# Start of the first projection pair: unit order, half-unit load and split, and an early warm-up instruction on the scalar engine

A Trainium2 kernel in raw Bass, reviewed for correctness before it was run.

## The reference

~~~python
import math
import jax, jax.numpy as jnp
from jax import lax
import numpy as np
D_MODEL = 2048
BATCH = 1
SEQ = 512
DEPTH = 1
DEC_BATCH = 8
DEC_SEQ = 1
PAST_LEN = 256
PAGE_SIZE = 128
HEAD_DIM = 64
N_HEADS = 16
D_ATTN = N_HEADS * HEAD_DIM
D_CONV = D_MODEL - D_ATTN
CONV_W = 3
DIL_STEPS = 128
DILATIONS = (1, 4, 16)
WINDOWS = tuple(DIL_STEPS * d for d in DILATIONS)
W_MAX = max(WINDOWS)
N_BUCKETS = 32
MAX_EXACT = N_BUCKETS // 2
MAX_DIST = W_MAX
D_FF = ((8 * D_MODEL + 2) // 3 + 255) // 256 * 256
D_PLE = 256
EPS = 1e-6
SPLITS = [D_ATTN, 2 * D_ATTN, 3 * D_ATTN, 3 * D_ATTN + D_CONV, 3 * D_ATTN + 2 * D_CONV]
D_IN = 3 * D_ATTN + 3 * D_CONV
kernel_name = "hymba_dilated_swa_shortconv_step"
def rms_norm(x, g):
    xf = x.astype(jnp.float32)
    y = xf * lax.rsqrt(jnp.mean(xf * xf, axis=-1, keepdims=True) + EPS)
    return (y * g.astype(jnp.float32)).astype(x.dtype)
def t5_bucket(dist):
    n = np.asarray(dist, np.int32)
    nf = np.maximum(n, 1).astype(np.float32)
    large = MAX_EXACT + (np.log(nf / MAX_EXACT) / np.float32(math.log(MAX_DIST / MAX_EXACT))
                         * (N_BUCKETS - MAX_EXACT)).astype(np.int32)
    large = np.minimum(large, N_BUCKETS - 1)
    return np.where(n < MAX_EXACT, n, large).astype(np.int32)
def merge_dilations(outs, maxes, dens):
    m_all = functools_max(maxes)
    ws = [den * jnp.exp(m - m_all) for m, den in zip(maxes, dens)]
    total = sum(ws)
    return sum(w[..., None] * o for w, o in zip(ws, outs)) / total[..., None]
def functools_max(arrs):
    out = arrs[0]
    for a in arrs[1:]:
        out = jnp.maximum(out, a)
    return out
def dilated_attention_prompt(q, k, v, rel_bias):
    B, S = q.shape[:2]
    span = max(DILATIONS) * DIL_STEPS
    Tp = -(-S // span) * span
    pad = ((0, 0), (0, Tp - S), (0, 0), (0, 0))
    qp, kp, vp = jnp.pad(q, pad), jnp.pad(k, pad), jnp.pad(v, pad)
    scale = HEAD_DIM ** -0.5
    qi = np.arange(DIL_STEPS)[:, None]
    kj = np.arange(2 * DIL_STEPS)[None, :]
    steps = DIL_STEPS + qi - kj
    band = (steps >= 0) & (steps <= DIL_STEPS)
    outs, maxes, dens = [], [], []
    for d in DILATIONS:
        L = Tp // d
        nb = L // DIL_STEPS
        def to_blocks(a):
            return a.reshape(B, L, d, N_HEADS, HEAD_DIM).transpose(0, 2, 1, 3, 4).reshape(
                B, d, nb, DIL_STEPS, N_HEADS, HEAD_DIM)
        def with_prev(a):
            prev = jnp.pad(a[:, :, :-1], ((0, 0), (0, 0), (1, 0), (0, 0), (0, 0), (0, 0)))
            return jnp.concatenate([prev, a], axis=3)
        def from_blocks(a):
            rest = a.shape[4:]
            return a.reshape(B, d, L, *rest).swapaxes(1, 2).reshape(B, Tp, *rest)
        qb = to_blocks(qp)
        kk = with_prev(to_blocks(kp))
        vv = with_prev(to_blocks(vp))
        bias = rel_bias[t5_bucket(d * np.clip(steps, 0, DIL_STEPS))]
        bias = jnp.transpose(bias, (2, 0, 1)).astype(jnp.float32)
        blk = np.arange(nb)[:, None, None]
        valid = band[None] & ((blk > 0) | (kj[None] >= DIL_STEPS))
        s = jnp.einsum('brnqhd,brnkhd->brnhqk', qb, kk,
                       preferred_element_type=jnp.float32) * scale + bias
        s = jnp.where(valid[None, None, :, None], s, -jnp.inf)
        m = jnp.max(s, axis=-1)
        e = jnp.exp(s - m[..., None])
        den = jnp.sum(e, axis=-1)
        o = jnp.einsum('brnhqk,brnkhd->brnqhd', e, vv.astype(jnp.float32))
        o = o / jnp.moveaxis(den, -1, -2)[..., None]
        outs.append(from_blocks(o)[:, :S])
        maxes.append(from_blocks(jnp.moveaxis(m, -1, -2))[:, :S])
        dens.append(from_blocks(jnp.moveaxis(den, -1, -2))[:, :S])
    return merge_dilations(outs, maxes, dens)
def dilated_attention_sample(q, k_new, v_new, cache_k, cache_v, rel_bias):
    S = q.shape[1]
    Lb = cache_k.shape[1]
    scale = HEAD_DIM ** -0.5
    j = np.arange(DIL_STEPS + 1)
    outs, maxes, dens = [], [], []
    for d in DILATIONS:
        idx = Lb + np.arange(S)[:, None] - d * j[None, :]
        valid = idx >= 0
        from_cache = (idx < Lb)[None, :, :, None, None]
        ci = np.clip(idx, 0, Lb - 1)
        ni = np.clip(idx - Lb, 0, S - 1)
        kg = jnp.where(from_cache, cache_k[:, ci], k_new[:, ni])
        vg = jnp.where(from_cache, cache_v[:, ci], v_new[:, ni])
        bias = rel_bias[t5_bucket(d * j)].T.astype(jnp.float32)
        s = jnp.einsum('bshd,bsjhd->bshj', q, kg,
                       preferred_element_type=jnp.float32) * scale + bias
        s = jnp.where(valid[None, :, None, :], s, -jnp.inf)
        m = jnp.max(s, axis=-1)
        e = jnp.exp(s - m[..., None])
        den = jnp.sum(e, axis=-1)
        o = jnp.einsum('bshj,bsjhd->bshd', e, vg.astype(jnp.float32)) / den[..., None]
        outs.append(o)
        maxes.append(m)
        dens.append(den)
    return merge_dilations(outs, maxes, dens)
def short_conv(u, buf, w):
    S = u.shape[1]
    up = jnp.concatenate([buf, u], axis=1)
    y = sum(w[t] * up[:, t:t + S] for t in range(CONV_W))
    return y, up[:, -(CONV_W - 1):]
def mix_inputs(x, g_mix, w_in, q_norm, k_norm):
    n = rms_norm(x, g_mix)
    proj = n @ w_in
    q, k, v, hc, bc, cc = jnp.split(proj, SPLITS, axis=-1)
    hs = x.shape[:2] + (N_HEADS, HEAD_DIM)
    q = rms_norm(q.reshape(hs), q_norm)
    k = rms_norm(k.reshape(hs), k_norm)
    v = v.reshape(hs)
    return q, k, v, cc * hc, bc
def mix_output(attn, conv, g_attn_out, g_conv_out, w_out):
    a = attn.reshape(attn.shape[:2] + (D_ATTN,))
    cat = jnp.concatenate([rms_norm(a, g_attn_out), rms_norm(conv, g_conv_out)], axis=-1)
    return cat @ w_out
def channel_and_ple(h, p, g_ffn, w_gate, w_up, w_down, g_ple, w_ple_gate, w_ple_proj):
    n = rms_norm(h, g_ffn)
    h = h + (jax.nn.silu(n @ w_gate) * (n @ w_up)) @ w_down
    gate = jax.nn.sigmoid(rms_norm(h, g_ple) @ w_ple_gate)
    return h + gate * (p @ w_ple_proj)
def setup_inputs(seed: int = 0) -> dict:
    key = jax.random.key(seed)
    ks = jax.random.split(key, 24)
    f32 = jnp.float32
    nrm = lambda k, shape, s=1.0: jax.random.normal(k, shape, f32) * s
    gain = lambda k, shape: 1.0 + 0.05 * jax.random.normal(k, shape, f32)
    L_buf = min(W_MAX, PAST_LEN)
    return {
        "x_prompt": nrm(ks[0], (BATCH, SEQ, D_MODEL)),
        "x_sample": nrm(ks[1], (DEC_BATCH, DEC_SEQ, D_MODEL)),
        "p_prompt": nrm(ks[2], (DEPTH, BATCH, SEQ, D_PLE)),
        "p_sample": nrm(ks[3], (DEPTH, DEC_BATCH, DEC_SEQ, D_PLE)),
        "cache_k": nrm(ks[4], (DEPTH, DEC_BATCH, L_buf, N_HEADS, HEAD_DIM)),
        "cache_v": nrm(ks[5], (DEPTH, DEC_BATCH, L_buf, N_HEADS, HEAD_DIM)),
        "state_conv": nrm(ks[6], (DEPTH, DEC_BATCH, CONV_W - 1, D_CONV)),
        "rel_bias": nrm(ks[7], (N_BUCKETS, N_HEADS), 0.5),
        "g_mix": gain(ks[8], (DEPTH, D_MODEL)),
        "w_in": nrm(ks[9], (DEPTH, D_MODEL, D_IN), D_MODEL ** -0.5),
        "q_norm": gain(ks[10], (DEPTH, HEAD_DIM)),
        "k_norm": gain(ks[11], (DEPTH, HEAD_DIM)),
        "conv_w": nrm(ks[12], (DEPTH, CONV_W, D_CONV), CONV_W ** -0.5),
        "g_attn_out": gain(ks[13], (DEPTH, D_ATTN)),
        "g_conv_out": gain(ks[14], (DEPTH, D_CONV)),
        "w_out": nrm(ks[15], (DEPTH, D_ATTN + D_CONV, D_MODEL), (D_ATTN + D_CONV) ** -0.5),
        "g_ffn": gain(ks[16], (DEPTH, D_MODEL)),
        "w_gate": nrm(ks[17], (DEPTH, D_MODEL, D_FF), D_MODEL ** -0.5),
        "w_up": nrm(ks[18], (DEPTH, D_MODEL, D_FF), D_MODEL ** -0.5),
        "w_down": nrm(ks[19], (DEPTH, D_FF, D_MODEL), D_FF ** -0.5),
        "g_ple": gain(ks[20], (DEPTH, D_MODEL)),
        "w_ple_gate": nrm(ks[21], (DEPTH, D_MODEL, D_MODEL), D_MODEL ** -0.5),
        "w_ple_proj": nrm(ks[22], (DEPTH, D_PLE, D_MODEL), D_PLE ** -0.5),
    }
def reference(x_prompt, x_sample, p_prompt, p_sample, cache_k, cache_v, state_conv,
              rel_bias, g_mix, w_in, q_norm, k_norm, conv_w, g_attn_out, g_conv_out, w_out,
              g_ffn, w_gate, w_up, w_down, g_ple, w_ple_gate, w_ple_proj):
    hp, hs = x_prompt, x_sample
    S = x_prompt.shape[1]
    kw = min(W_MAX, S)
    kp_l, vp_l, cp_l, ks_l, vs_l, cs_l = [], [], [], [], [], []
    for i in range(DEPTH):
        q, k, v, u, bc = mix_inputs(hp, g_mix[i], w_in[i], q_norm[i], k_norm[i])
        attn = dilated_attention_prompt(q, k, v, rel_bias).astype(hp.dtype)
        buf0 = jnp.zeros((hp.shape[0], CONV_W - 1, D_CONV), u.dtype)
        cy, c_new = short_conv(u, buf0, conv_w[i])
        hp = hp + mix_output(attn, bc * cy, g_attn_out[i], g_conv_out[i], w_out[i])
        hp = channel_and_ple(hp, p_prompt[i], g_ffn[i], w_gate[i], w_up[i], w_down[i],
                             g_ple[i], w_ple_gate[i], w_ple_proj[i])
        kp_l.append(k[:, S - kw:])
        vp_l.append(v[:, S - kw:])
        cp_l.append(c_new)
        q, k, v, u, bc = mix_inputs(hs, g_mix[i], w_in[i], q_norm[i], k_norm[i])
        attn = dilated_attention_sample(q, k, v, cache_k[i], cache_v[i], rel_bias).astype(hs.dtype)
        cy, c_new = short_conv(u, state_conv[i].astype(u.dtype), conv_w[i])
        hs = hs + mix_output(attn, bc * cy, g_attn_out[i], g_conv_out[i], w_out[i])
        hs = channel_and_ple(hs, p_sample[i], g_ffn[i], w_gate[i], w_up[i], w_down[i],
                             g_ple[i], w_ple_gate[i], w_ple_proj[i])
        ks_l.append(k)
        vs_l.append(v)
        cs_l.append(c_new)
    k_prompt = jnp.stack(kp_l)
    v_prompt = jnp.stack(vp_l)
    conv_prompt = jnp.stack(cp_l)
    k_sample = jnp.stack(ks_l)
    v_sample = jnp.stack(vs_l)
    conv_sample = jnp.stack(cs_l)
    return (hp, hs, k_prompt, v_prompt, conv_prompt, k_sample, v_sample, conv_sample)
_drawn_inputs = setup_inputs
def setup_inputs(seed=0):
    import zlib
    import numpy as np
    out = dict(_drawn_inputs(seed))
    spreads = {}
    factors = {'g_ple': 21.502}
    for name, (base, spread) in spreads.items():
        noise = np.random.default_rng([zlib.crc32(name.encode()), seed]).standard_normal(out[name].shape)
        drawn = base * np.exp(spread * noise) if base else spread * noise
        out[name] = __import__('jax').numpy.asarray(drawn.astype(out[name].dtype))
    for name, factor in factors.items():
        out[name] = (out[name] * factor).astype(out[name].dtype)
    return out
~~~

## The kernel before

This version passed the check below.

Parts that the change does not touch are left out, as marked.

~~~python
from contextlib import ExitStack
import numpy as np
import concourse.bass as bass
from concourse import mybir
F32 = mybir.dt.float32
F32R = mybir.dt.float32r
ALU = mybir.AluOpType
ACT = mybir.ActivationFunctionType
X = mybir.AxisListType.X
P = 128
D_MODEL, SEQ, DEC, PAST = 2048, 512, 8, 256
HEADS, HD = 16, 64
D_ATTN = HEADS * HD
D_CONV = D_MODEL - D_ATTN
D_FF, D_PLE = 5632, 256
BUCKETS, MAX_EXACT, MAX_DIST = 32, 16, 2048
DIL_STEPS, DILATIONS = 128, (1, 4, 16)
EPS = 1e-6
MASKED = -1e30
T = SEQ + DEC
HALF = T // 2
KT = D_MODEL // P
KA = D_ATTN // P
KC = D_CONV // P
QB = SEQ // P
KU = 8
UNIT = KU * P
RAW, HILO = 2, 4
KP2 = KT // 2
EARLY = KP2 // 2
FT = D_FF // P
PAIRS = FT
TURN = 4
DOWN = ((4,), (7, 7), (8, 7), (6, 5))
CHUNKS = len(DOWN)
KCACHE = PAST // P
KP = D_PLE // P
BIAS_W = 640
ROW_W = PAST + 1
V_, K_, Q_, H_, C_, B_ = 2 * D_ATTN, D_ATTN, 0, 3 * D_ATTN, 3 * D_ATTN + 2 * D_CONV, 3 * D_ATTN + D_CONV
KINDS = (V_, K_, Q_, H_, C_, B_)
PAIR_UNITS = 2 * len(KINDS)
U_CONV = KA * PAIR_UNITS
U_ATTN = U_CONV + KT
U_G = U_ATTN + KT
G_UNITS = 7 * PAIRS
U_D = U_G + G_UNITS
U_CHUNK = [U_D + KT * sum(len(d) for d in DOWN[:c]) for c in range(CHUNKS)]
U_PLE = U_D + KT * sum(len(d) for d in DOWN)
F_CHUNK = [sum(sum(d) for d in DOWN[:c]) for c in range(CHUNKS + 1)]
PT = 4
U_GATE = U_PLE + KT // PT
T_CONV = KA * len(KINDS)
T_ATTN = T_CONV + KT
T_D = T_ATTN + KT
T_PLE = T_D + CHUNKS * KT
T_GATE = T_PLE + KT
ROWS = dict(mix=0, ffn=KT, ple=2 * KT, attn=3 * KT, conv=3 * KT + KA, taps=3 * KT + KA + KC)
ROWS["q"] = ROWS["taps"] + 3 * KC
ROWS["k"] = ROWS["q"] + 1
N_ROWS = ROWS["k"] + 1
SQ_X = 0
SQ_CONV = SQ_X + 2 * (KC + KA - 1)
SQ_ATTN = SQ_X + 2 * (KC + KA)
SQ_FFN = SQ_ATTN
SQ_PLE = SQ_FFN + 2 * KT
N_X, N_CONV, N_ATTN, N_FFN, N_PLE = range(1, 6)
CONSTANTS = 13
PIECES = 8
XP = KT // PIECES
START_SPLITS = (1, 8)
X_SQUARES = (range(0, 4), range(4, 8), range(8, 12), range(12, KT))
X_OF = (0, 3, 1, 4, 5, 6, 2)
Z_, X_, Y_, W_ = (0, 0), (0, 1), (1, 0), (1, 1)
BANK_OF = (Z_, X_, Z_, Y_, W_, X_, Y_)
def bucket_table():
    dist = SEQ - 1 - np.arange(BIAS_W)
    n = np.maximum(dist, 1)
    large = MAX_EXACT + (np.log(n.astype(np.float32) / MAX_EXACT)
                         / np.float32(np.log(MAX_DIST / MAX_EXACT)) * (BUCKETS - MAX_EXACT)).astype(np.int32)
    bucket = np.where(dist < MAX_EXACT, dist, np.minimum(large, BUCKETS - 1))
    count = sum(((dist >= 0) & (dist % d == 0) & (dist <= d * DIL_STEPS)).astype(int) for d in DILATIONS)
    table = np.zeros((BUCKETS + 1, BIAS_W), np.float32)
    for x in range(BIAS_W):
        if count[x]:
            table[bucket[x], x] = 1.0
# ... lines 87 to 90 left out
class Span:
    def __init__(self, first, per=0, turn=0):
        assert first % HILO == 0 and per % HILO == 0
        self.first, self.per, self.turn = first, per, turn
    def count(self, u):
        return self.turn * self.per + (self.first + u + 1)
    def landed(self, u):
        first = self.first - G_UNITS if self.first >= U_D else self.first
        return self.turn * (16 * self.per // RAW) + 16 * ((first + u) // RAW + 1)
def build(nc, cache_k, cache_v, state_conv, rel_bias, w_in, w_out, w_down, w_ple_gate, w_gate, w_up,
          w_ple_proj, x_tiles, p_tiles, old_state, gains, table,
          y_tiles, k_tiles, v_tiles, u_tail, old_passed):
    bias_dram = nc.dram_tensor("bias_dram", (HEADS, BIAS_W), F32, kind="Internal").ap()
    skew_dram = nc.dram_tensor("skew_dram", (HEADS, P, SEQ), F32, kind="Internal").ap()
    row_dram = nc.dram_tensor("row_dram", (KA, DEC, 2, ROW_W), F32, kind="Internal").ap()
    h_dram = nc.dram_tensor("h_dram", (P, KT, T), F32, kind="Internal").ap()
    f_dram = nc.dram_tensor("f_dram", (P, FT, 2, T), F32, kind="Internal").ap()
    ctx = ExitStack()
    def sem(name):
        return ctx.enter_context(nc.semaphore(name))
    def sb(name, shape, dt=F32, scope=None):
        return (scope or ctx).enter_context(nc.sbuf_tensor(name, shape, dt))
# ... lines 113 to 199 left out
    t_odd = tmp[:, 0:2, :].rearrange("p a t -> p (a t)").rearrange("p (n h) -> p n h", h=HALF)
    def halves(tile):
        return tile.rearrange("p (h t) -> p h t", h=2)
    third = (halves(acc_attn), halves(rstd[:, :]))
# ... lines 204 to 213 left out
    def block_22(n):
        return blocks[:, 3 + n % 2, :]
    def mixed(t):
        return (slots_c if t < KT // 2 else slots_a)[:, t % (KT // 2), :, :]
    def f_slot(c, n):
# ... lines 219 to 233 left out
    acc = ctx.enter_context(nc.psum_tensor("acc", [P, 2, 2, 512], F32))
    aux = ctx.enter_context(nc.psum_tensor("aux", [P, 4, 512], F32))
    BANK_S, BANK_D, BANK_T, BANK_O = range(4)
    def bank(at):
        return acc[:, at[0], at[1], 0:HALF]
    def pair_of(tile):
        return tile.rearrange("p n (h t) -> p n h t", h=2)
    def first_down(m):
        return (spare, spare_low, acc_of(0), acc_of(1))[m]
    def first_to(u):
        return aux[:, BANK_T, 0:HALF] if u == 2 else bank(BANK_OF[u])
    def acc_of(slot):
        return acc[:, slot, :, 0:HALF]
    spare, spare_low = aux[:, BANK_T:BANK_O + 1, 0:HALF], aux[:, BANK_S:BANK_D + 1, 0:HALF]
    aux_sum = (aux.rearrange("p b f -> p (b f)")[:, 0:2 * (1024 - HALF)]
               .rearrange("p (h t) -> p h t", h=2)[:, :, 0:HALF])
    landed = [sem(f"unit_landed{i}") for i in range(RAW)]
    s_whi = sem("weights_hi_written")
    s_wlo = sem("weights_split")
    s_unit = sem("unit_multiplied")
    s_read = sem("product_read")
    s_x = sem("operand_tile_split")
    s_xhi = sem("operand_hi_written")
    l_table, l_state = sem("table_landed"), sem("state_landed")
    l_x = [sem(f"x_tiles_landed{g}") for g in range(PIECES)]
    l_gains = sem("gains_landed")
    s_const, s_table, s_bias = sem("constants"), sem("bias_gathered"), sem("bias_rows")
    s_xsq, s_xadd, s_vkq = sem("x_squared"), sem("x_squares_added"), sem("first_vkq_scaled")
    d_bias, d_skew, d_rows = sem("bias_stored"), sem("skew_stored"), sem("row_bias_stored")
    d_state = sem("old_state_passed_on")
    s_sq, s_ssq, s_root, s_inv = sem("squared"), sem("heads_summed"), sem("root_ready"), sem("inverse_ready")
    s_qk, s_cols = sem("qk_normed"), sem("sample_cols")
    s_qkhi, s_khi2, s_qk2 = sem("qk_hi"), sem("k_hi_doubled"), sem("qk_split")
    s_nat, s_vhi, s_v2 = sem("v_transposed"), sem("v_hi"), sem("v_split")
    s_u, s_tap, s_conv = sem("u_ready"), sem("conv_tap"), sem("conv_ready")
    s_ident, s_sqs, s_zero, s_pad = (sem("identity_cleared"), sem("squares_step"), sem("squares_cleared"),
                                     sem("u_padded"))
    d_v, d_k, d_u = sem("v_stored"), sem("k_stored"), sem("u_tail_stored")
    l_skew = sem("skew_landed")
    s_score, s_biased, s_nmax, s_exp = sem("scores"), sem("biased"), sem("row_max_negated"), sem("exponentials")
    s_rden, s_prob, s_pt, s_pthi, s_pt2, s_pv, s_o = (sem("row_sum_inverted"), sem("probabilities"),
                                                      sem("probs_transposed"), sem("probs_hi"), sem("probs_split"),
# ... lines 276 to 309 left out
                                                sem("last_half_times_p"), sem("last_half_added"))
    d_y = sem("y_stored")
    s_freed, s_passed = sem("sync_waits_passed"), sem("pool_waits_passed")
    FIRST = Span(0)
    block = ctx.enter_context(nc.Block())
    @block.sync
    def _(sp):
        def load(at, u, w, k0, nk, tile, width=P):
            if not (at.first + u < RAW):
                sp.wait_ge(s_wlo, at.count(u) - RAW)
                sp.sem_inc(s_freed, 1)
            sp.dma_start(wraw[:, u % RAW, 0:nk * width],
                         w[bass.ds(tile, 1), :, k0 * width:(k0 + nk) * width].squeeze(0)).then_inc(landed[u % RAW], 16)
        def load_x(g):
            sp.dma_start(hid[:, g * XP:(g + 1) * XP, :], x_tiles[:, g * XP:(g + 1) * XP, :]).then_inc(l_x[g], 16)
        def pair(at, j, first=False):
            for n, kind in enumerate(KINDS):
                load(at, 2 * n, w_in, 0, KU, j + kind // P)
                if first and n == 0:
                    load_x(2)
                load(at, 2 * n + 1, w_in, KU, KU, j + kind // P)
                if first and n == 0:
                    load_x(4)
                    load_x(6)
        load_x(0)
        pair(FIRST, 0, first=True)
        with sp.Fori(0, KA - 1) as a:
            pair(Span(PAIR_UNITS, PAIR_UNITS, a), a + 1)
        for part, m0 in enumerate((KT // 2, 0)):
            with sp.Fori(0, 2) as i:
                at = Span(U_CONV + part * KT // 2, 4, i)
                for b in range(4):
                    load(at, b, w_out, KA, KC, i * 4 + (m0 + b))
        with sp.Fori(0, KT // 4) as i:
            at = Span(U_ATTN, 4, i)
            for b in range(4):
                load(at, b, w_out, 0, KA, i * 4 + b)
        def block(to, w, row, parity, tile, landed_at):
            sp.dma_start(to, w[bass.ds(tile + row, 1), :, parity * UNIT:(parity + 1) * UNIT].squeeze(0)
                         ).then_inc(landed_at, 16)
        def block_pair(i, first=False, last=False):
            for e, w in enumerate((w_gate, w_up)):
# ... lines 352 to 361 left out
                if not (first and e == 0):
                    sp.wait_ge(s_wlo, i * 14 + (U_G + 7 * e - 7 + 5))
                    sp.sem_inc(s_freed, 1)
                if e == 0:
# ... lines 366 to 374 left out
        def load_hidden(c, n):
            sp.dma_start(f_slot(c, n).bitcast(F32), f_dram[:, F_CHUNK[c] + n, :, :]
                         ).then_inc(l_f[c][n // DOWN[c][0]] if c else l_f0[n], 16)
        sp.wait_ge(s_wlo, U_D)
        sp.wait_ge(s_sum, 4 * PAIRS)
        sp.wait_ge(d_fhi, 16 * 2)
# ... lines 381 to 386 left out
        for m in range(2, KT):
            load(Span(U_D), m, w_down, 0, DOWN[0][0], m)
            if m == 4:
                sp.wait_ge(s_unit, U_D)
                sp.wait_ge(s_ev, 6 * PAIRS)
                sp.wait_ge(d_flo[0], 16 * 5)
# ... lines 393 to 409 left out
                        load_hidden(c + 1, 2 * i + part - 1)
        for i in range(KT // PT):
            load(Span(U_PLE), i, w_ple_proj, 0, KP, i, PT * P)
        with sp.Fori(0, KT // 2) as i:
            at = Span(U_GATE, 4, i)
            for b in range(2):
                load(at, 2 * b, w_ple_gate, 0, KU, i * 2 + b)
                load(at, 2 * b + 1, w_ple_gate, KU, KU, i * 2 + b)
        for h in range(2):
            sp.wait_ge(s_hy, h + 1)
            sp.dma_start(y_tiles[:, KT - 1, h * HALF:(h + 1) * HALF], hid[:, KT - 1, h * HALF:(h + 1) * HALF]
                         ).then_inc(d_last, 16)
    @block.tensor
    def _(pe):
        mm = nc.tensor.matmul
        def unit(at, u, operand, tiles, slot, first, last, ready=None, between=None, n0=0, signal=True, to=None):
            pe.wait_ge(s_wlo, at.count(u))
            to = acc_of(slot) if to is None else to
            for n, kt in enumerate(tiles):
                if between:
                    between(n)
                if ready:
                    pe.wait_ge(ready[0], ready[1] + n)
                w_h = whi[:, u % HILO, (n0 + n) * P:(n0 + n + 1) * P]
                w_l = wlo[:, u % HILO, (n0 + n) * P:(n0 + n + 1) * P]
                x = operand(kt)
                begin, end = first and n == 0, last and n == len(tiles) - 1
                for h in range(2):
                    mm(to[:, h, :], w_h, x[:, 0, h * HALF:(h + 1) * HALF], start=begin, stop=False)
                for h in range(2):
                    mm(to[:, h, :], w_h, x[:, 1, h * HALF:(h + 1) * HALF], start=False, stop=False)
                for h in range(2):
                    done = mm(to[:, h, :], w_l, x[:, 0, h * HALF:(h + 1) * HALF], start=False, stop=end)
            if signal:
                done.then_inc(s_unit, 1)
        def spread_sum(lhs, tile):
            for h in range(2):
                done = mm(aux_sum[:, h, :], lhs[:, :], tile[:, h * HALF:(h + 1) * HALF], start=True, stop=True)
            return done
        def column_sums(tile):
            for b in range(QB):
                mm(aux[:, BANK_D, b:b + 1], tile[:, b * P:(b + 1) * P], ones[:, 0:1], start=True, stop=True)
# ... lines 452 to 539 left out
                if a is not None:
                    pe.wait_ge(s_pt2, 8 * a + 8)
                else:
                    pe.wait_ge(s_vkq, 3)
                pe.wait_ge(s_read, 6 * j + 3)
                for b in range(QB):
                    done = nc.tensor.transpose(aux[:, BANK_T, b * P:(b + 1) * P], v_t[:, b * P:(b + 1) * P], ident[:, :])
                done.then_inc(s_nat, 1)
            if g == 11 and a is not None:
                pe.wait_ge(s_out, 4 * a + 2)
        def pair(at, j, a):
            for g in range(PAIR_UNITS):
                n = g // 2
                if g % 2 == 0 and (a is not None or n >= 2):
                    pe.wait_ge(s_read, 6 * j + (n - 1))
                unit(at, g, mixed, range(g % 2 * KU, (g % 2 + 1) * KU), n % 2, g % 2 == 0, g % 2 == 1,
                     (s_x, g * KU + 1) if a is None and g < 2 else None)
                if a is None and g == 0:
                    pe.wait_ge(l_table, 32)
                    for h in range(2):
                        done = mm(aux[0:HEADS, BANK_S + h, 0:BIAS_W // 2], rel[:, :],
                                  table_sb[:, h * BIAS_W // 2:(h + 1) * BIAS_W // 2], start=True, stop=True)
                    done.then_inc(s_table, 1)
                if a is None and g == 5:
                    pe.wait_ge(s_bias, 1)
                    pe.wait_ge(s_xadd, KT - 1)
                    column_sums(x_sum).then_inc(s_nsum, 1)
                if a is None and g == 6:
                    pe.wait_ge(s_ninv, N_X)
                    for b in range(QB):
                        nc.tensor.transpose(aux[:, BANK_S, b * P:(b + 1) * P], gsq[:, b:b + 1].broadcast_to([P, P]),
                                            ident[:, :])
# ... lines 572 to 575 left out
                heads(j, a, g)
        pe.wait_ge(s_const, CONSTANTS)
        pair(FIRST, 0, None)
        with pe.Fori(0, KA - 1) as a:
# ... lines 580 to 596 left out
        for i in range(2, KT):
# ... lines 598 to 607 left out
            if i == KT - 1:
                pe.wait_ge(s_sqs, SQ_ATTN)
                spread_sum(ones, acc_attn).then_inc(s_nsum, 1)
        with pe.Fori(0, 4) as i:
            at = Span(U_ATTN, 4, i)
            for b in range(4):
                pe.wait_ge(s_read, i * 4 + (T_ATTN + b - 1))
                unit(at, b, mixed, range(KC, KT), b % 2, True, True, (s_x, KT + KC + 1) if b == 0 else None)
        def triple(to, w, u, p):
            w_h = whi[:, w % HILO, p * P:(p + 1) * P]
            w_l = wlo[:, w % HILO, p * P:(p + 1) * P]
# ... lines 619 to 627 left out
        def first_products(at):
            for u in range(4):
                pe.wait_ge(s_wlo, at.count(u))
                if u in (0, 3):
                    pe.wait_ge(s_read, T_D - 1 + u // 3)
# ... lines 633 to 637 left out
            for p in range(EARLY, KP2):
                pe.wait_ge(s_lo_a, p - EARLY + 1)
                done = triple(first_to(0), 0, 0, p)
            done.then_inc(s_unit, 1)
            for p in range(EARLY, KP2 - 1):
                pe.wait_ge(s_lo_b, p - EARLY + 1)
                triple(first_to(2), 2, 2, p)
            for p in range(EARLY, KP2):
                pe.wait_ge(s_xp, p + 1)
                done = triple(first_to(1), 1, 1, p)
                if p == KP2 - 1:
                    done.then_inc(s_unit, 1)
                    triple(first_to(2), 2, 2, p).then_inc(s_unit, 1)
                done = triple(first_to(3), 3, 3, p)
            done.then_inc(s_unit, 1)
        def gate_up(at, it, r, fresh=False):
            first = fresh and r == 0
            if first:
                first_products(at)
            for u in range(4 if first else 0, 7):
                w = 7 * r + u
                pe.wait_ge(s_wlo, at.count(w))
                if u == 0:
                    pe.wait_ge(s_cp, it * 8 + 2 * r)
# ... lines 662 to 669 left out
                if u == 6:
                    pe.wait_ge(s_ev, it * 24 + (6 * r + 2))
                triples(w, u, range(KP2)).then_inc(s_unit, 1)
                if first and u == 4:
                    pe.wait_ge(s_hsum, KT - 1)
                    spread_sum(ones, acc_h).then_inc(s_nsum, 1)
        for r in range(TURN):
            gate_up(Span(U_G), 0, r, fresh=True)
        with pe.Fori(1, PAIRS // TURN) as it:
            for r in range(TURN):
                gate_up(Span(U_G, 7 * TURN, it), it, r)
        def down_units(c, part):
            n0 = sum(DOWN[c][:part])
            return lambda n: f_slot(c, n), range(n0, n0 + DOWN[c][part])
# ... lines 684 to 736 left out
        at = Span(U_GATE + KT * 2 - 4)
        pe.wait_ge(s_wlo, at.count(3))
        for h in range(2):
            out, side = acc_of(1)[:, h, :], slice(h * HALF, (h + 1) * HALF)
# ... lines 741 to 749 left out
    def _(act):
        on = nc.scalar.activation
        def split(at, u, width=UNIT):
            act.wait_ge(landed[u % RAW], at.landed(u))
            if not (at.first + u < HILO):
                act.wait_ge(s_unit, at.count(u) - HILO)
            on(whi[:, u % HILO, 0:width], wraw[:, u % RAW, 0:width], ACT.Copy).then_inc(s_whi, 1)
        def root_of(tile, width):
            return on(halves(tile[:, :]), aux_sum, ACT.Sqrt, bias=EPS, scale=1.0 / width)
        def attention(a, g):
# ... lines 760 to 767 left out
            if g in (5, 9):
                e = (g - 5) // 4
                act.wait_ge(s_pv, 4 * a + 2 * (e + 1))
                on(o_low[e * HD:(e + 1) * HD, :], aux[(1 - e) * HD:(2 - e) * HD, BANK_O, :], ACT.Copy).then_inc(s_olow, 1)
            if g <= 7:
                w = (g % QB + 1) * P
# ... lines 774 to 780 left out
        def q_hi(j):
            act.wait_ge(s_qk, 2 * j + 2)
            on(q_both[0][0:HD, :], q_t[0:HD, 0:SEQ], ACT.Copy)
            on(q_both[1][HD:P, :], q_t[HD:P, 0:SEQ], ACT.Copy).then_inc(s_qkhi, 1)
        def heads(j, a, g, last):
            if g == 7:
# ... lines 787 to 813 left out
            if g == 10:
# ... lines 815 to 823 left out
                if not last:
                    q_hi(j)
        def pair(at, j, a, last=False):
            for g in range(PAIR_UNITS):
                split(at, g + HILO)
# ... lines 829 to 837 left out
                    attention(a, g)
                heads(j, a, g, last)
                if last and g == 10:
                    act.wait_ge(s_unit, U_CONV - 1)
                    for c in range(KC - 1):
                        act.wait_ge(s_conv, c + 1)
                        conv_hi(c)
        def conv_hi(c):
            operand_hi(c, hid[:, KA + c, :], ROWS["conv"] + c).then_inc(s_xhi, 1)
        def operand_hi(m, source, gain):
            return on(mixed(m)[:, 0, :], source, ACT.Copy, scale=cols[:, gain:gain + 1])
        act.dma_start(cols[:, :], gains).then_inc(l_gains, 16)
        for g in range(1, PIECES, 2):
            act.dma_start(hid[:, g * XP:(g + 1) * XP, :], x_tiles[:, g * XP:(g + 1) * XP, :]).then_inc(l_x[g], 16)
        act.dma_start(state_t[:, :, :], old_state).then_inc(l_state, 16)
        act.wait_ge(l_gains, 16)
        for t in range(KT):
            if t % XP == 0:
                act.wait_ge(l_x[t // XP], 16)
            operand_hi(t, hid[:, t, :], ROWS["mix"] + t).then_inc(s_xhi, 1)
            if t in START_SPLITS:
                split(FIRST, START_SPLITS.index(t))
        split(FIRST, 2)
        split(FIRST, 3)
        act.wait_ge(s_table, 1)
        on(bias_sb.rearrange("h (a w) -> h a w", a=2), aux[0:HEADS, BANK_S:BANK_D + 1, 0:BIAS_W // 2], ACT.Copy
           ).then_inc(s_bias, 1)
        def square_x(t):
            if t > 2:
                act.wait_ge(s_xadd, t - 2)
            on(x_sum if t == 0 else tmp[:, t % 2, :], hid[:, t, :], ACT.Square).then_inc(s_xsq, 1)
        pair(FIRST, 0, None)
        with act.Fori(0, KA - 2) as a:
            pair(Span(PAIR_UNITS, PAIR_UNITS, a), a + 1, a)
        pair(Span((KA - 1) * PAIR_UNITS), KA - 1, KA - 2, last=True)
        at = Span(U_CONV)
# ... lines 874 to 895 left out
        def block_hi(at, it, r, v):
# ... lines 897 to 907 left out
            else:
                act.wait_ge(s_sum, it * 16 + (4 * r + {1: 2, 3: 1, 5: 4, 6: 3}[v]))
                source = sum_2 if v in (1, 6) else sum_1
            act.wait_ge(s_unit, at.count(w) - HILO)
            on(whi[:, w % HILO, :], source, ACT.Copy).then_inc(s_whi, 1)
        def half_scaled(p):
            act.wait_ge(s_h, KT + 2 * p + 2)
            if p >= 2:
                act.wait_ge(s_parts, 4 * (p - 1))
            g0 = ROWS["ffn"] + 2 * p
            on(b12[:, p % 2, :], hid[:, 2 * p, HALF:T], ACT.Copy, scale=cols[:, g0:g0 + 1]).then_inc(s_b12, 1)
        def even_top_hi(p):
            g0 = ROWS["ffn"] + 2 * p
# ... lines 921 to 929 left out
        def square_h(i):
            act.wait_ge(s_h, KT + i + 1)
            if i > 1:
                act.wait_ge(s_hsum, i - 1)
            on(acc_h if i == 0 else gsq[:, :], hid[:, i, :], ACT.Square).then_inc(s_hsq, 1)
        for i in range(KT):
            if i + HILO < KT:
# ... lines 937 to 945 left out
            if i < KT - 1:
                square_h(i)
        act.wait_ge(s_unit, U_G)
        for p in range(EARLY, KP2):
            if p == KP2 - 1:
# ... lines 951 to 961 left out
        def gate_up(at, it, r, fresh=False, last=False):
# ... lines 963 to 965 left out
            for u in range(7):
                w = 7 * r + u
                act.wait_ge(s_unit, at.count(w))
                if u == 0:
                    if not first:
                        act.wait_ge(s_ev, it * 24 + (6 * r - 5))
                        act.wait_ge(s_c11, it * 4 + r)
                    on(q1_t, bank(Z_), ACT.Copy).then_inc(s_cp, 1)
                if u == 2:
                    if r % 2 == 0:
# ... lines 976 to 1071 left out
    def _(dve):
        V = nc.vector
        def split(at, u, width=UNIT):
            dve.wait_ge(s_whi, at.count(u))
            V.tensor_tensor(wlo[:, u % HILO, 0:width], wraw[:, u % RAW, 0:width],
                            whi[:, u % HILO, 0:width].bitcast(F32), ALU.subtract).then_inc(s_wlo, 1)
        def scaled(out, slot, by, source=None):
            return V.tensor_tensor(halves(out), acc_of(slot) if source is None else source, halves(by[:, :]), ALU.mult)
        def operand_lo(m, source, gain):
            return V.scalar_tensor_tensor(mixed(m)[:, 1, :], source, cols[:, gain:gain + 1],
                                          mixed(m)[:, 0, :].bitcast(F32), ALU.mult, ALU.subtract)
        def attention(a, g, final=False):
            if 1 <= g <= 8:
# ... lines 1085 to 1087 left out
                V.tensor_tensor(ptlo[:, 0:c % QB + 1, c % 2, :], aux[:, BANK_T, 0:w].rearrange("p (k f) -> p k f", f=P),
                                pthi[:, 0:c % QB + 1, c % 2, :].bitcast(F32), ALU.subtract).then_inc(s_pt2, 1)
            if g == 5 or g == 9:
                e = (g - 5) // 4
# ... lines 1092 to 1173 left out
        def norm_q(j, a):
            norm_head(q_t, ROWS["q"], 2 * j + 1)
            V.tensor_copy(qkv_s[:, 0, :], q_t[:, SEQ:T]).then_inc(s_cols, 1)
            if a is not None:
                dve.wait_ge(s_out, 4 * a + 1)
            V.tensor_copy(qkv_s[:, 2, :], v_t[:, SEQ:T]).then_inc(s_cols, 1)
        def q_lo(j):
            dve.wait_ge(s_qkhi, 2 * j + 2)
            for e in range(2):
                rows, others = slice(e * HD, (e + 1) * HD), slice((1 - e) * HD, (2 - e) * HD)
                done = V.tensor_tensor(q_both[e][others, :], q_t[rows, 0:SEQ], q_both[e][rows, :].bitcast(F32),
                                       ALU.subtract)
            done.then_inc(s_qk2, 1)
        def v_lo(j):
            dve.wait_ge(s_vhi, j + 1)
            for e in range(2):
                own, other = slice(e * HD, (e + 1) * HD), slice((1 - e) * HD, (2 - e) * HD)
                done = V.tensor_tensor(v_both[:, :, e, other],
                                       aux[:, BANK_T, :].rearrange("p (b f) -> p b f", b=QB)[:, :, own],
                                       v_both[:, :, e, own].bitcast(F32), ALU.subtract)
            done.then_inc(s_v2, 1)
        def heads(j, a, g, last):
            if a is None and g == 5:
                dve.wait_ge(d_bias, 16)
                V.memset(u_t[:, 0:2], 0.0).then_inc(s_pad, 1)
            if g == 1:
                dve.wait_ge(s_unit, 12 * j + 2)
                if a is None:
                    V.tensor_copy(halves(v_t[:, :]), acc_of(0)).then_inc(s_read, 1)
                else:
                    dve.wait_ge(d_v, 16 * j)
                    scaled(v_t[:, :], 0, rstd).then_inc(s_read, 1)
            if g == 3:
                dve.wait_ge(s_unit, 12 * j + 4)
                if a is None:
                    V.tensor_copy(halves(k_t[:, :]), acc_of(1)).then_inc(s_read, 1)
                else:
                    dve.wait_ge(d_k, 16 * j)
                    scaled(k_t[:, :], 1, rstd).then_inc(s_read, 1)
            if a is None and g < 4:
                for t in X_SQUARES[g]:
                    if t > 0:
                        dve.wait_ge(s_xsq, t + 1)
                        if t > 1:
                            dve.wait_ge(s_xadd, t - 1)
                        V.tensor_tensor(x_sum, x_sum, tmp[:, t % 2, :], ALU.add).then_inc(s_xadd, 1)
            if g == 5:
                dve.wait_ge(s_unit, 12 * j + 6)
                if a is None:
                    V.tensor_copy(halves(q_t[:, :]), acc_of(0)).then_inc(s_read, 1)
                    dve.wait_ge(s_nroot, N_X)
                    V.reciprocal(gsq[:, 0:QB], gsq[:, 0:QB])
                    V.reciprocal(gsq[0:DEC, QB:QB + 1], gsq[0:DEC, QB:QB + 1]).then_inc(s_ninv, 1)
                else:
                    dve.wait_ge(s_qkhi, 2 * j)
                    scaled(q_t[:, :], 0, rstd).then_inc(s_read, 1)
            if a is None and g == 6:
                dve.wait_ge(s_xspread, 1)
                V.tensor_copy(rstd[:, 0:SEQ], aux[:, BANK_S, :])
                V.tensor_copy(rstd[:, SEQ:T], aux[:, BANK_D, 0:DEC]).then_inc(s_xwide, 1)
                dve.wait_ge(s_xwide, 1)
                dve.wait_ge(s_read, 3)
                for tile in (k_t, q_t, v_t):
                    V.tensor_tensor(tile[:, :], tile[:, :], rstd[:, :], ALU.mult).then_inc(s_vkq, 1)
            if g == 7:
                dve.wait_ge(s_unit, 12 * j + 8)
                if a is not None:
                    dve.wait_ge(s_conv, j)
                scaled(conv[:, :], 1, rstd).then_inc(s_read, 1)
            if g == 9:
                dve.wait_ge(s_unit, 12 * j + 10)
                scaled(gate_t[:, :], 0, rstd).then_inc(s_read, 1)
                dve.wait_ge(s_read, 6 * j + 5)
                if a is not None:
# ... lines 1248 to 1265 left out
            if g == 11:
                dve.wait_ge(s_unit, 12 * j + 12)
                scaled(gate_t[:, :], 1, rstd).then_inc(s_read, 1)
                if last:
                    v_lo(j)
# ... lines 1271 to 1274 left out
        def conv_taps(j, a):
# ... lines 1276 to 1282 left out
            for n, t in enumerate((1, 0)):
# ... lines 1284 to 1286 left out
                V.scalar_tensor_tensor(conv[:, SEQ:T], old[:, :, t], tap(t), conv[:, SEQ:T],
                                       ALU.mult, ALU.add).then_inc(s_tap, 1)
        def norm_head(tile, gain, n):
            dve.wait_ge(s_root, n + 1)
            V.reciprocal(qk_rstd[:, :], qk_rstd[:, :]).then_inc(s_inv, 1)
# ... lines 1292 to 1294 left out
            dve.wait_ge(s_qk, n + 1)
        def pair(at, j, a, last=False):
            for g in range(PAIR_UNITS):
                if not (last and g == PAIR_UNITS - 1):
# ... lines 1299 to 1307 left out
                split(at, PAIR_UNITS - 1 + HILO)
        def conv_lo(c):
            dve.wait_ge(s_xhi, KT + c + 1)
            operand_lo(c, hid[:, KA + c, :], ROWS["conv"] + c).then_inc(s_x, 1)
        V.memset(ones[:, :], 1.0).then_inc(s_const, 1)
        V.memset(rel[BUCKETS:BUCKETS + 1, :], 1.0).then_inc(s_const, 1)
        V.memset(acc_conv, 0.0).then_inc(s_const, 1)
        V.memset(acc_attn, 0.0).then_inc(s_const, 1)
        for e in range(2):
            for d in range(2):
                V.memset(headsum[e * HD:(e + 1) * HD, d * HD:(d + 1) * HD], float(e == d)).then_inc(s_const, 1)
                V.memset(half_mask[e * HD:(e + 1) * HD, d:d + 1], float(e == d)).then_inc(s_const, 1)
        for t in range(KT):
            dve.wait_ge(s_xhi, t + 1)
            operand_lo(t, hid[:, t, :], ROWS["mix"] + t).then_inc(s_x, 1)
            if t in START_SPLITS:
                split(FIRST, START_SPLITS.index(t))
        split(FIRST, 2)
        split(FIRST, 3)
        dve.wait_ge(s_const, CONSTANTS)
        dve.wait_ge(l_state, 16)
        dve.wait_ge(l_gains, 16)
        pair(FIRST, 0, None)
        with dve.Fori(0, KA - 2) as a:
            pair(Span(PAIR_UNITS, PAIR_UNITS, a), a + 1, a)
        pair(Span((KA - 1) * PAIR_UNITS), KA - 1, KA - 2, last=True)
        at = Span(U_CONV)
        for i in range(KT):
            m = (KA + i) % KT
            if i == 0:
                dve.wait_ge(s_nroot, N_CONV)
                V.reciprocal(gsq[:, 0:QB], gsq[:, 0:QB])
                V.reciprocal(gsq[0:DEC, QB:QB + 1], gsq[0:DEC, QB:QB + 1]).then_inc(s_ninv, 1)
                dve.wait_ge(s_wide, 1)
                V.tensor_copy(rstd[:, 0:SEQ], aux[:, BANK_S, :])
                V.tensor_copy(rstd[:, SEQ:T], aux[:, BANK_D, 0:DEC]).then_inc(s_wide, 1)
                dve.wait_ge(s_wide, 2)
            else:
                split(at, i + HILO)
            dve.wait_ge(s_unit, U_CONV + i + 1)
            if i > 0:
                dve.wait_ge(s_h, i)
            scaled(act_t[:, :], i % 2, rstd, spare if i == 2 else None).then_inc(s_read, 1)
            dve.wait_ge(s_read, T_CONV + i + 1)
            dve.wait_ge(l_res[i % 2], 16 * (i // 2 + 1))
# ... lines 1353 to 1361 left out
            if i < KA - 1 or i == 13:
                t = min(i, KA - 1)
                dve.wait_ge(s_xhi, KT + KC + t + 1)
                operand_lo(KC + t, hid[:, t, :], ROWS["attn"] + t).then_inc(s_x, 1)
            if i == 1:
                q_lo(KA - 1)
# ... lines 1368 to 1370 left out
        def block_sum(at, it, r, n):
            nn = it * 4 + r
            if n == 1:
                dve.wait_ge(l_21, nn * 16 + 16)
                dve.wait_ge(l_22[r % 2], it * 32 + (r // 2 * 16 + 16))
                dve.wait_ge(s_wlo, at.count(7 * r - 2))
                out, a, b = sum_1, block_21, block_22(r)
            if n == 2:
                dve.wait_ge(l_11, nn * 16 + 16)
                dve.wait_ge(s_wlo, at.count(7 * r - 1))
                dve.wait_ge(s_sum, it * 16 + (4 * r + 1))
                out, a, b = sum_2, sum_1, block_11
            if n == 3:
                dve.wait_ge(l_12, nn * 16 + 16)
                dve.wait_ge(s_sum, it * 16 + (4 * r + 2))
                dve.wait_ge(s_wlo, at.count(7 * r + 1))
                out, a, b = sum_2, sum_2, block_12
            if n == 4:
                dve.wait_ge(s_wlo, at.count(7 * r + 3))
                out, a, b = sum_1, block_11, block_21
            V.tensor_tensor(out, a, b, ALU.add).then_inc(s_sum, 1)
        def block_lo(at, r, v):
            w = 7 * r + v
            source = (block_11, sum_2, block_12, sum_1, block_22(r), sum_1, sum_2)[v]
            dve.wait_ge(s_whi, at.count(w))
            V.tensor_tensor(wlo[:, w % HILO, :], source, whi[:, w % HILO, :].bitcast(F32), ALU.subtract
                            ).then_inc(s_wlo, 1)
        def blocks_ahead(at, it, r, v):
            if v == 0:
# ... lines 1400 to 1437 left out
        def square_added(m):
            dve.wait_ge(s_hsq, m + 1)
            if m > 1:
                dve.wait_ge(s_hsum, m - 1)
            V.tensor_tensor(acc_h, acc_h, gsq[:, :], ALU.add).then_inc(s_hsum, 1)
        V.tensor_scalar(odd_minus[:, :], cols[:, ROWS["ffn"]:ROWS["ffn"] + KT].rearrange("p (n a) -> p n a", a=2)[:, :, 1],
                        -1.0, None, ALU.mult).then_inc(s_minus, 1)
# ... lines 1445 to 1642 left out
    def _(pool):
        G = nc.gpsimd
# ... lines 1645 to 1822 left out
def kernel(**inputs):
# ... lines 1824 to 1830 left out
    args = [nc.dram_tensor(n, a.shape, mybir.dt.from_np(a.dtype), kind="ExternalInput").ap()
# ... lines 1832 to 1834 left out
    args += [nc.dram_tensor(f"out_{n}", s, F32, kind="ExternalOutput").ap() for n, s in outs.items()]
# ... lines 1836 to 1846 left out
~~~

## The change

The change lets the tensor engine begin sooner. The first weight unit is loaded and split into hi and lo parts as two halves, so products with x tiles 0 to 3 can start after half a unit has landed. In the first pair only, the V and K products are interleaved by contraction half: units 0 and 1 use x tiles 0 to 7, and units 2 and 3 use tiles 8 to 15. The second unit therefore needs no x tile that is still on its way. One small Copy on the scalar engine, placed before the wait for the gains, moves its start-up cost under the loads.

~~~diff
--- before.py
+++ after.py
@@ -67,9 +67,10 @@
 N_X, N_CONV, N_ATTN, N_FFN, N_PLE = range(1, 6)
 CONSTANTS = 13
 PIECES = 8
 XP = KT // PIECES
-START_SPLITS = (1, 8)
+START_SPLITS = (1, 5)
+HALF_UNIT = UNIT // 2
 X_SQUARES = (range(0, 4), range(4, 8), range(8, 12), range(12, KT))
 X_OF = (0, 3, 1, 4, 5, 6, 2)
 Z_, X_, Y_, W_ = (0, 0), (0, 1), (1, 0), (1, 1)
 BANK_OF = (Z_, X_, Z_, Y_, W_, X_, Y_)
@@ -256,8 +257,9 @@
     s_xhi = sem("operand_hi_written")
     l_table, l_state = sem("table_landed"), sem("state_landed")
     l_x = [sem(f"x_tiles_landed{g}") for g in range(PIECES)]
     l_gains = sem("gains_landed")
+    l_begin, s_begin_hi, s_begin = sem("first_half_unit_landed"), sem("first_half_unit_hi"), sem("first_half_unit_split")
     s_const, s_table, s_bias = sem("constants"), sem("bias_gathered"), sem("bias_rows")
     s_xsq, s_xadd, s_vkq = sem("x_squared"), sem("x_squares_added"), sem("first_vkq_scaled")
     d_bias, d_skew, d_rows = sem("bias_stored"), sem("skew_stored"), sem("row_bias_stored")
     d_state = sem("old_state_passed_on")
@@ -321,19 +323,27 @@
             sp.dma_start(wraw[:, u % RAW, 0:nk * width],
                          w[bass.ds(tile, 1), :, k0 * width:(k0 + nk) * width].squeeze(0)).then_inc(landed[u % RAW], 16)
         def load_x(g):
             sp.dma_start(hid[:, g * XP:(g + 1) * XP, :], x_tiles[:, g * XP:(g + 1) * XP, :]).then_inc(l_x[g], 16)
-        def pair(at, j, first=False):
+        def pair(at, j):
             for n, kind in enumerate(KINDS):
                 load(at, 2 * n, w_in, 0, KU, j + kind // P)
-                if first and n == 0:
-                    load_x(2)
                 load(at, 2 * n + 1, w_in, KU, KU, j + kind // P)
-                if first and n == 0:
-                    load_x(4)
-                    load_x(6)
-        load_x(0)
-        pair(FIRST, 0, first=True)
+        def first_pair():
+            tile = KINDS[0] // P
+            load_x(0)
+            sp.dma_start(wraw[:, 0, 0:HALF_UNIT], w_in[tile, :, 0:HALF_UNIT]).then_inc(l_begin, 16)
+            sp.dma_start(wraw[:, 0, HALF_UNIT:UNIT], w_in[tile, :, HALF_UNIT:UNIT]).then_inc(landed[0], 16)
+            load_x(2)
+            load(FIRST, 1, w_in, 0, KU, KINDS[1] // P)
+            load_x(4)
+            load_x(6)
+            for n in range(2):
+                load(FIRST, 2 + n, w_in, KU, KU, KINDS[n] // P)
+            for n, kind in enumerate(KINDS[2:]):
+                load(FIRST, 2 * n + 4, w_in, 0, KU, kind // P)
+                load(FIRST, 2 * n + 5, w_in, KU, KU, kind // P)
+        first_pair()
         with sp.Fori(0, KA - 1) as a:
             pair(Span(PAIR_UNITS, PAIR_UNITS, a), a + 1)
         for part, m0 in enumerate((KT // 2, 0)):
             with sp.Fori(0, 2) as i:
@@ -421,12 +431,17 @@
                          ).then_inc(d_last, 16)
     @block.tensor
     def _(pe):
         mm = nc.tensor.matmul
-        def unit(at, u, operand, tiles, slot, first, last, ready=None, between=None, n0=0, signal=True, to=None):
-            pe.wait_ge(s_wlo, at.count(u))
+        def unit(at, u, operand, tiles, slot, first, last, ready=None, between=None, n0=0, signal=True, to=None, begun=False):
+            if begun:
+                pe.wait_ge(s_begin, 1)
+            else:
+                pe.wait_ge(s_wlo, at.count(u))
             to = acc_of(slot) if to is None else to
             for n, kt in enumerate(tiles):
+                if begun and n == KU // 2:
+                    pe.wait_ge(s_wlo, at.count(u))
                 if between:
                     between(n)
                 if ready:
                     pe.wait_ge(ready[0], ready[1] + n)
@@ -551,10 +566,14 @@
             for g in range(PAIR_UNITS):
                 n = g // 2
                 if g % 2 == 0 and (a is not None or n >= 2):
                     pe.wait_ge(s_read, 6 * j + (n - 1))
-                unit(at, g, mixed, range(g % 2 * KU, (g % 2 + 1) * KU), n % 2, g % 2 == 0, g % 2 == 1,
-                     (s_x, g * KU + 1) if a is None and g < 2 else None)
+                if a is None and g < 4:
+                    part = g // 2
+                    unit(at, g, mixed, range(part * KU, (part + 1) * KU), g % 2, part == 0, part == 1,
+                         (s_x, part * KU + 1) if g % 2 == 0 else None, begun=g == 0)
+                else:
+                    unit(at, g, mixed, range(g % 2 * KU, (g % 2 + 1) * KU), n % 2, g % 2 == 0, g % 2 == 1)
                 if a is None and g == 0:
                     pe.wait_ge(l_table, 32)
                     for h in range(2):
                         done = mm(aux[0:HEADS, BANK_S + h, 0:BIAS_W // 2], rel[:, :],
@@ -849,14 +868,22 @@
         act.dma_start(cols[:, :], gains).then_inc(l_gains, 16)
         for g in range(1, PIECES, 2):
             act.dma_start(hid[:, g * XP:(g + 1) * XP, :], x_tiles[:, g * XP:(g + 1) * XP, :]).then_inc(l_x[g], 16)
         act.dma_start(state_t[:, :, :], old_state).then_inc(l_state, 16)
+        act.wait_ge(s_const, CONSTANTS)
+        on(gsq[:, 0:1], ones[:, 0:1], ACT.Copy)
         act.wait_ge(l_gains, 16)
         for t in range(KT):
             if t % XP == 0:
                 act.wait_ge(l_x[t // XP], 16)
             operand_hi(t, hid[:, t, :], ROWS["mix"] + t).then_inc(s_xhi, 1)
-            if t in START_SPLITS:
+            if t == 0:
+                act.wait_ge(l_begin, 16)
+                on(whi[:, 0, 0:HALF_UNIT], wraw[:, 0, 0:HALF_UNIT], ACT.Copy).then_inc(s_begin_hi, 1)
+            elif t == START_SPLITS[0]:
+                act.wait_ge(landed[0], 16)
+                on(whi[:, 0, HALF_UNIT:UNIT], wraw[:, 0, HALF_UNIT:UNIT], ACT.Copy).then_inc(s_whi, 1)
+            elif t in START_SPLITS:
                 split(FIRST, START_SPLITS.index(t))
         split(FIRST, 2)
         split(FIRST, 3)
         act.wait_ge(s_table, 1)
@@ -1195,15 +1222,12 @@
         def heads(j, a, g, last):
             if a is None and g == 5:
                 dve.wait_ge(d_bias, 16)
                 V.memset(u_t[:, 0:2], 0.0).then_inc(s_pad, 1)
-            if g == 1:
+            if g == 1 and a is not None:
                 dve.wait_ge(s_unit, 12 * j + 2)
-                if a is None:
-                    V.tensor_copy(halves(v_t[:, :]), acc_of(0)).then_inc(s_read, 1)
-                else:
-                    dve.wait_ge(d_v, 16 * j)
-                    scaled(v_t[:, :], 0, rstd).then_inc(s_read, 1)
+                dve.wait_ge(d_v, 16 * j)
+                scaled(v_t[:, :], 0, rstd).then_inc(s_read, 1)
             if g == 3:
                 dve.wait_ge(s_unit, 12 * j + 4)
                 if a is None:
                     V.tensor_copy(halves(k_t[:, :]), acc_of(1)).then_inc(s_read, 1)
@@ -1216,8 +1240,11 @@
                         dve.wait_ge(s_xsq, t + 1)
                         if t > 1:
                             dve.wait_ge(s_xadd, t - 1)
                         V.tensor_tensor(x_sum, x_sum, tmp[:, t % 2, :], ALU.add).then_inc(s_xadd, 1)
+            if a is None and g == 2:
+                dve.wait_ge(s_unit, 3)
+                V.tensor_copy(halves(v_t[:, :]), acc_of(0)).then_inc(s_read, 1)
             if g == 5:
                 dve.wait_ge(s_unit, 12 * j + 6)
                 if a is None:
                     V.tensor_copy(halves(q_t[:, :]), acc_of(0)).then_inc(s_read, 1)
@@ -1319,9 +1346,17 @@
                 V.memset(half_mask[e * HD:(e + 1) * HD, d:d + 1], float(e == d)).then_inc(s_const, 1)
         for t in range(KT):
             dve.wait_ge(s_xhi, t + 1)
             operand_lo(t, hid[:, t, :], ROWS["mix"] + t).then_inc(s_x, 1)
-            if t in START_SPLITS:
+            if t == 0:
+                dve.wait_ge(s_begin_hi, 1)
+                V.tensor_tensor(wlo[:, 0, 0:HALF_UNIT], wraw[:, 0, 0:HALF_UNIT],
+                                whi[:, 0, 0:HALF_UNIT].bitcast(F32), ALU.subtract).then_inc(s_begin, 1)
+            elif t == START_SPLITS[0]:
+                dve.wait_ge(s_whi, 1)
+                V.tensor_tensor(wlo[:, 0, HALF_UNIT:UNIT], wraw[:, 0, HALF_UNIT:UNIT],
+                                whi[:, 0, HALF_UNIT:UNIT].bitcast(F32), ALU.subtract).then_inc(s_wlo, 1)
+            elif t in START_SPLITS:
                 split(FIRST, START_SPLITS.index(t))
         split(FIRST, 2)
         split(FIRST, 3)
         dve.wait_ge(s_const, CONSTANTS)
~~~

## The check

The check is the build for the chip, then a run in the instruction-level simulator with its race detector on. The run must end, and the outputs must be finite and agree with the reference within bounds. The ways it can end:

A. it passes
B. a data race: two accesses to the same memory (SBUF, PSUM or DRAM) that nothing orders, a PSUM bank conflict among them
C. a semaphore race: a wait that different increments can meet, or an increment or clear that is not ordered with a wait and can change what the wait sees
D. deadlock or hang: instructions wait on each other for ever, whether the build finds the cycle, the simulator stops, or the run times out
E. NaN or inf turns up in an output or on the way
F. wrong values: finite, but they differ from the reference by more than the check allows
G. a read of memory that was never written or still holds another tile's data, or an access out of bounds
H. the build refuses the kernel: no space, an operand or instruction that the hardware rules do not allow, or a check of the builder such as low-precision accumulation
I. the chip stops the program with an error

## The review, before the run

**Unit identity, SP against PE.** This carries the most risk, because two engines must agree on a new order.
- SP loads unit 0 as V columns 0:512 and 512:1024, and unit 1 as K with `k0=0`. Units 2 and 3 are `load(FIRST, 2 + n, w_in, KU, KU, KINDS[n] // P)`, the second halves of V and K.
- PE uses `part = g // 2`, slot `g % 2`, start when `part == 0`. Unit 0 is V tiles 0–7 in slot 0, unit 1 is K tiles 0–7 in slot 1, and units 2 and 3 finish V and K.
- Units 4–11 come from `2 * n + 4` and `2 * n + 5` over `KINDS[2:]`, which is the old order.

**PSUM.** Two accumulation groups are now open at once. `acc` is [P, 2, 2, 512] fp32, so slot 0 holds banks 0–1 and slot 1 holds banks 2–3. By the Trainium skill's PSUM page a starting matmul clears bits only in its own 2 KiB bank, so neither group disturbs the other. The table product goes to `aux`.
- V is complete at unit 2. DVE reads it at g == 2 after `dve.wait_ge(s_unit, 3)`.
- K is read at g == 3 after `s_unit` 4.
- PE reuses slot 0 at g = 4 after `s_read` 1, and slot 1 at g = 6 after `s_read` 2. V still increments before K, so later `s_read` counts are unchanged.

**Half unit.** `HALF_UNIT` is 512, four tiles, matching `KU // 2` in `unit`.
- Chain for the first half: `l_begin` 16, ACT hi, `s_begin_hi`, DVE lo, `s_begin`, PE.
- Chain for the second half: `landed[0]` 16, `s_whi` 1, `s_wlo` 1, then PE's inner wait at n == 4.
- The halves are disjoint columns of `wraw`, `whi` and `wlo`, so the overlapping DMA, ACT, DVE and PE accesses do not touch.

**Slot reuse.**
- Unit 2 overwrites `wraw` slot 0 after `s_wlo >= 1`. That increment is on DVE's second half, which follows its first half in program order, and each followed ACT's read.
- Unit 3 waits for `s_wlo` 2.
- ACT's split of unit 4 into `whi` slot 0 waits for `s_unit` 1.

**Counts.**
- `landed[0]` gets 16 from the second half of unit 0, and 32 stands for unit 2. The unit 2 DMA cannot issue until ACT has passed the first wait.
- `s_whi` and `s_wlo` get one increment for unit 0.
- `s_freed` still gets ten increments from units 2–11.
- Each new semaphore has one producer.

**x readiness.** g = 0 waits for `s_x` 1 to 8 and g = 2 for 9 to 16. g = 1 and g = 3 reuse tiles PE has already waited for.

**Deadlock.**
- SP issues `load_x(2)`, unit 1, `load_x(4)` and `load_x(6)` before its first blocking wait, so ACT's wait for unit 1 at t = 5 is met.
- Unit 2 waits for DVE at t = 1, and unit 3 for DVE at t = 5.
- PE at g = 4 needs DVE's V copy at g = 2. That copy needs unit 2, whose split precedes DVE's `pair`, and x squares from ACT that need no `s_read`.

**ACT warm-up.** `on(gsq[:, 0:1], ones[:, 0:1], ACT.Copy)` follows `act.wait_ge(s_const, CONSTANTS)`, so `ones` is written.
- Twelve of the thirteen increments are DVE memsets ahead of its x loop. The other must come from omitted code. PE already waited for all thirteen before any matmul, so that increment cannot need PE.
- Later users of `gsq` depend on ACT results issued after the warm-up. The existing unsignalled `V.reciprocal` before a signalled one relies on the same in-order completion.

**Least trust.** The warm-up: the allocation of `gsq` and the start of Pool are not shown, so an alias or an early writer cannot be excluded by a visible line. Three more semaphores are a smaller unknown.

**Numerics.** Each output accumulates the same terms in the same order. Shapes and dtypes match the old split, and integer `tile` indexing yields [P, 512].

A 0.90, B 0.03, C 0.015, D 0.02, E 0.005, F 0.01, G 0.005, H 0.01, I 0.005

Forecast: A.

## The result

The version passed the check. It also gave the right result on a Trainium2 chip.

## Which parts matter

Each of these was run through the same check:

- the change without its part at lines 858 to 1205 (from `if t in START_SPLITS:`) of the kernel before: deadlocked ("DeadlockException: Deadlock detected! / simulate(): machine quiescent with 20 timeline(s) still parked — deadlock: /   core 0 I-10874: parked on SemWait { wait: SyncWait { sync_type: semaphore, id: 124, ant_name: Some("bias_rows"), wait_mode: sem_ge_imm, wait_value: Some(1), wait_reg: None }, receive_overhead_ns: 8 }")
- the change without its part at lines 1220 to 1323 (from `if g == 5:`) of the kernel before: deadlocked ("DeadlockException: Deadlock detected! / simulate(): machine quiescent with 8 timeline(s) still parked — deadlock: /   core 0 I-10870: parked on SemWait { wait: SyncWait { sync_type: semaphore, id: 124, ant_name: Some("bias_rows"), wait_mode: sem_ge_imm, wait_value: Some(1), wait_reg: None }, receive_overhead_ns: 8 }")

## Why

**Two runs with a part left out decide how the half-unit chain hangs together.** In code order, PE's first unit stands at `pe.wait_ge(s_begin, 1)`, ahead of the table product that increments `s_table`. ACT waits for `s_table` before the copy that increments `s_bias` ("bias_rows"). DVE alone increments `s_begin`, after its own `dve.wait_ge(s_begin_hi, 1)`. ACT alone increments `s_begin_hi`.

- Lines 858 to 1205 left out: ACT keeps the old split branch, so nothing increments `s_begin_hi`. DVE stands at its t == 0 wait, ahead of the subtraction that would increment `s_begin` and of the t == 1 increment of `s_wlo`. PE therefore waits for DVE. SP waits for `s_wlo` 1 before loading unit 2, and ACT's `split(FIRST, 2)`, which needs `landed[0]` 32, waits for that load.
- Lines 1220 to 1323 left out: DVE keeps the old split branch, so nothing increments `s_begin`. PE stands before its first matmul, and ACT's wait for `s_table` stands behind it.

Both runs deadlocked with a wait on "bias_rows" for value 1. PE's own `pe.wait_ge(s_bias, 1)` comes after unit 5, so PE had not reached it. The parked waiter named in the message is in code not printed. Each run also undid part of the V copy move, which neither run got far enough to show.

**Load order and product order.** SP loads V first half, K first half, V second half, K second half. PE reads unit g with `part = g // 2` and slot `g % 2`, so each unit meets its own x tiles and its own sum. Keeping the old load order with the new PE order would multiply V's second half by x tiles 0 to 7 and add it to K's sum: wrong values, not run.

**Two open sums.** Slot 0 is banks 0 and 1 of `acc`, slot 1 is banks 2 and 3, and each half of 260 fp32 fits one bank. On trn2 a starting matmul clears only its own bank's bits (Trainium skill, "PSUM — Partial Sum Buffer"). Had the slot stayed `n % 2`, K's first half would start over V's open sum; not run.

**V copy.** V is complete after unit 2. The copy now waits for `s_unit` 3 at g == 2, before K's at g == 3. Units 4 and 6 wait for `s_read` 1 and 2, so slot 0 and slot 1 are free in that order. Left at g == 1 with `s_unit` 2, the copy could read half a sum; not run.

**Buffer halves.** PE waits for `s_wlo` 1 at n == 4, where columns 512 to 1023 begin. The reload of `wraw` slot 0 waits for the same increment, which DVE gives after both of its reads.

**What is not settled.** No run isolates the warm-up copy, the new unit order or the inner wait. The thirteenth `s_const` increment and the allocation of `gsq` are in code not printed; the pass says only that the checked run met no fault there. No timing is shown.

## On a chip

The version also gave the right result on a Trainium2 chip, so for that run nothing of correctness stays open. A simulator pass alone would leave the real timing between engines and queues untried, and nothing shown tells how much earlier the tensor engine starts.

## The review in hindsight

The forecast was right. The deciding step was to set SP's load list beside PE's `part` and `g % 2`, and then to count `s_unit` 3 and `s_read` 1 and 2 for the moved V copy. Its half-unit chain from `l_begin` to `s_begin` is also what the two left-out runs bear out, since each removes a link and hangs.

One argument was incomplete. On the warm-up it wrote "so that increment cannot need PE". The new `act.wait_ge(s_const, CONSTANTS)` makes ACT wait before its x loop, so the thirteenth increment must also not need ACT's later work. DVE's existing wait for `CONSTANTS` comes after its x loop, which already follows ACT, so it does not close this. The pass does.

## What to carry to other kernels

When a first piece of work is cut into halves with new semaphores, follow each new semaphore from its one increment to its wait on every engine. Both runs here that dropped one engine's side of the chain deadlocked, and the message named a semaphore further down the chain.
When products are interleaved, set the load order beside the consumer's indices, and check that sums open together lie in different PSUM banks, since on trn2 a starting matmul clears the written bits over its whole bank in the quadrants it writes.
